# A change to a kernel

A Trainium2 kernel in Tile. Each change is traced through the code before it is run; then its result is given, and at the end why.

## The inputs

From the reference program:

~~~python
D_MODEL = 1024
BATCH = 1
SEQ = 1024
DEPTH = 1
A_HEADS = 4
A_HEAD_DIM = 64
A_WIDTH = A_HEADS * A_HEAD_DIM
IDX_HEADS = 4
IDX_DIM = 64
TOPK_MAX = 256
B_GROUPS = 4
B_WIDTH = 256
B_GROUP_DIM = B_WIDTH // B_GROUPS
CHUNK = 128
C_HEADS = 4
C_HEAD_DIM = 32
C_V_DIM = 2 * C_HEAD_DIM
C_WIDTH = C_HEADS * C_V_DIM
N_BRANCH = 3
D_FF = 4 * D_MODEL
Q_BLOCK = 128
EPS = 1e-6
NEG = -1e30
IN_SIZES = (
    A_WIDTH, A_WIDTH, A_WIDTH,
    IDX_HEADS * IDX_DIM, IDX_DIM, IDX_HEADS,
    2 * B_WIDTH,
    C_HEADS * 2 * C_HEAD_DIM,
    C_HEADS * 2 * C_HEAD_DIM,
    C_WIDTH,
    N_BRANCH * D_MODEL,
)
N_IN = sum(IN_SIZES)
kernel_name = "hybrid_dsa_gmlp_diffattn_gated"
_first_inputs = setup_inputs
_narrow_inputs = setup_inputs
~~~

The reference program's inputs, by name, type and shape:

~~~text
x: float32 [1, 1024, 1024]
attn_norm_g: float32 [1, 1024]
w_in: float32 [1, 1024, 5444]
idx_k_norm_g: float32 [1, 64]
idx_k_norm_b: float32 [1, 64]
sgu_norm_g: float32 [1, 256]
sgu_norm_b: float32 [1, 256]
sgu_w_s: float32 [1, 4, 128, 128]
sgu_b_s: float32 [1, 4, 128]
diff_lambda: float32 [1, 4, 32]
diff_subln_g: float32 [1, 64]
w_branch_a: float32 [1, 256, 1024]
w_branch_b: float32 [1, 256, 1024]
w_branch_c: float32 [1, 256, 1024]
w_out: float32 [1, 1024, 1024]
mlp_norm_g: float32 [1, 1024]
w_ff1: float32 [1, 1024, 4096]
w_ff2: float32 [1, 4096, 1024]
final_norm_g: float32 [1024]
~~~

## The kernel

This version passes the check below. Parts that the changes do not touch are left out, as marked.

~~~python
import math
from contextlib import ExitStack, nullcontext
import concourse.bass as bass
import concourse.tile as tile
from concourse import mybir
from concourse.masks import make_identity
F32 = mybir.dt.float32
F32R = mybir.dt.float32r
BF16 = mybir.dt.bfloat16
F16 = mybir.dt.float16
I32 = mybir.dt.int32
AF = mybir.ActivationFunctionType
ALU = mybir.AluOpType
P = 128
S = 1024
D = 1024
NT = S // P
KC = D // P
D_FF = 4096
TOPK = 256
EPS = 1e-6
NEG = -1e30
LAM_INIT = 0.8 - 0.6 * math.exp(0.0)
INT_MIN = -(2 ** 31)
INT_MAX = 2 ** 31 - 1
GELU_C = math.sqrt(2.0 / math.pi)
O_AQ, O_AK, O_AV, O_IQ, O_IK, O_B, O_CQ, O_CK, O_CV, O_G = (
    0, 256, 512, 768, 1024, 1092, 1604, 1860, 2116, 2372)
IKW = 68
def trunk_kernel(tc, x, attn_g, w_in, ikg, ikb, sgug, sgub, sguw, sgubs, dlam, dsub,
# ... lines 31 to 34 left out
    w_out, w_ff1, w_ff2, out = w_out[0], w_ff1[0], w_ff2[0], out[0]
    with ExitStack() as top:
        cst = top.enter_context(tc.tile_pool(name="cst", bufs=1, reuse_waits="tile"))
        bigctx = top.enter_context(ExitStack())
        wp = bigctx.enter_context(tc.tile_pool(name="wp", bufs=1, reuse_waits="tile", side="right"))
        big = bigctx.enter_context(tc.tile_pool(name="big", bufs=4, reuse_waits="tile", side="right"))
        dram = top.enter_context(tc.tile_pool(name="dram", bufs=1, space=bass.MemoryType.DRAM))
        def dma(dst, src):
            nc.sync.dma_start(dst, src)
        spool = [None]
        def small(shape, name, bufs=4, dtype=F32):
            return spool[0].tile(shape, dtype, name=name, tag=name, bufs=bufs)
        def hi(t):
            return t.bitcast(F32)
        def load_slab(pool, src, k0, c0, kc, nb, bufs):
            br, bh, bl = bufs
            shape = [P, kc, nb]
            sz = "%d" % (kc * nb)
            raw = pool.tile(shape, F32, name="wr", tag="wr" + sz, bufs=br)
            dma(raw, src[k0:k0 + kc * P, c0:c0 + nb].rearrange("(k p) n -> p k n", p=P))
            if bh:
                H = pool.tile(shape, F32R, name="wh", tag="wh" + sz, bufs=bh)
                L = pool.tile(shape, F32R, name="wl", tag="wl" + sz, bufs=bl)
            else:
                HL = pool.tile([P, 2, kc, nb], F32R, name="whl", tag="whl" + sz, bufs=bl)
                H, L = HL[:, 0], HL[:, 1]
            nc.scalar.copy(H, raw)
            nc.gpsimd.tensor_tensor(L, raw, hi(H), op=ALU.subtract)
            return H, L
        def mm(ps, pairs, gate=None):
            n = len(pairs)
            for i, (st, mv) in enumerate(pairs):
                with tc.issue_after(gate()) if gate else nullcontext():
                    nc.tensor.matmul(ps, st, mv, start=(i == 0), stop=(i == n - 1))
        def split_pairs(chunks):
            pairs = []
            for sh, sl, mh, ml in chunks:
                pairs += [(sh, mh), (sh, ml), (sl, mh)]
            return pairs
        W1 = (2, 3, 3)
        ident = cst.tile([P, P], F32, name="ident")
        make_identity(nc, ident)
        nhalf = cst.tile([P, 8], F32, name="nhalf")
        nc.vector.memset(nhalf, -0.5)
        def rstd_of(ms, shape, name):
            r = small(shape, name)
            nc.gpsimd.tensor_tensor(r, ms, nhalf[:, 0:shape[1]], op=ALU.pow)
            return r
        def rms_apply(xt, gbc, dst, junk):
            ssq = small([P, 1], "ssq")
            nc.scalar.activation(junk, xt, AF.Square, accum_out=ssq)
            ms = small([P, 1], "ms")
            nc.vector.tensor_scalar(ms, ssq, 1.0 / D, EPS, op0=ALU.mult, op1=ALU.add)
            r = rstd_of(ms, [P, 1], "rstd")
            return nc.vector.scalar_tensor_tensor(dst, xt, r, gbc, op0=ALU.mult, op1=ALU.mult)
        def to_T(hn, i, TH, TL, tpool):
            half, c = divmod(i, 4)
            for cg in range(2):
                tp = tpool.tile([P, 4, P], F32, name="tp", tag="tp")
                for k in range(4):
                    nc.tensor.transpose(tp[:, k, :], hn[:, (4 * cg + k) * P:(4 * cg + k + 1) * P], ident)
                dH = TH[half][:, 4 * cg:4 * cg + 4, c * P:(c + 1) * P]
                dL = TL[half][:, 4 * cg:4 * cg + 4, c * P:(c + 1) * P]
                nc.scalar.copy(dH, tp)
                nc.vector.tensor_tensor(dL, tp, hi(dH), op=ALU.subtract)
        def big_pair(name):
            Hs = [big.tile([P, 8, 512], F32R, name=name + "H", tag="big") for _ in range(2)]
            Ls = [big.tile([P, 8, 512], F32R, name=name + "L", tag="big") for _ in range(2)]
            return Hs, Ls
        t_g = {z: [dram.tile([P, S], F32, name="t_%s%d" % (z, j)) for j in range(8)] for z in "abc"}
        y_s = {z: [[dram.tile([P, S], F32, name="y_%s%d%d" % (z, l, c)) for c in range(2)] for l in range(2)]
               for z in "abc"}
        hH, hL = big_pair("h")
        with ExitStack() as ph:
            p1 = ph.enter_context(tc.tile_pool(name="p1", bufs=1, reuse_waits="tile"))
            spool[0] = p1
            pss = ph.enter_context(tc.tile_pool(name="pss", bufs=3, space=bass.MemoryType.PSUM))
            pst = ph.enter_context(tc.tile_pool(name="pst", bufs=2, space=bass.MemoryType.PSUM))
            pso = ph.enter_context(tc.tile_pool(name="pso", bufs=1, space=bass.MemoryType.PSUM))
            psm = ph.enter_context(tc.tile_pool(name="psm", bufs=2, space=bass.MemoryType.PSUM))
            def stk(name, dtype=F32R):
                return p1.tile([P, S], dtype, name=name, tag="stk", bufs=6)
            NE = 4
            def ebuf(name, dtype=F32):
                return p1.tile([P, S], dtype, name=name, tag="E", bufs=NE)
            def eu(name, dtype=F32):
                return p1.tile([P, 1088], dtype, name=name, tag="Eu", bufs=2)
            def ring(tag, bufs, n, dt=F32):
                def f(name, shape=(P, n), dtype=dt):
                    return p1.tile(list(shape), dtype, name=name, tag=tag, bufs=bufs)
                return f
# ... lines 126 to 132 left out
            YW = 2176
            def ybuf(name, dtype=F32R):
                return p1.tile([P, YW], dtype, name=name, tag="y", bufs=2)
            def mmps():
                return psm.tile([P, 512], F32, name="mm", tag="mm")
            def spsum():
                return pss.tile([P, 512], F32, name="S", tag="S")
            def load_cols(c0):
                return [load_slab(wp, w_in, 512 * i, c0, 4, 256, W1) for i in range(2)]
            def load_st(c0):
                return load_slab(wp, w_in, 0, c0, 8, P, W1)
            warm = pt("warm", dtype=BF16)
            nc.vector.memset(warm, 1.0)
            wps = pso.tile([P, 512], F32, name="O", tag="O")
            for _ in range(12):
                nc.tensor.matmul(wps, warm[:, 0:P], warm, start=True, stop=True)
            AHEAD = 2
            xts, normed = [], []
            g_bc = stk("g_bc", F32)
            for i in range(NT):
# ... lines 153 to 155 left out
                if i == 0:
# ... lines 157 to 162 left out
                    for s in range(2):
                        raw = wp.tile([P, 4, 256], F32, name="wr", tag="wr1024", bufs=W1[0])
# ... lines 165 to 181 left out
                to_T(xt, i, hH, hL, pst)
            def cols(slabs):
                return {k: (slabs[k // 4][0][:, k % 4, :], slabs[k // 4][1][:, k % 4, :]) for k in range(KC)}
            def tok_chunks(i, ws):
                half, c = divmod(i, 4)
                cs = slice(c * P, (c + 1) * P)
                return [(hH[half][:, k, cs], hL[half][:, k, cs]) + ws[k] for k in range(KC)]
            def tr_chunks(half, w, lo=0):
                H, L = w
                return [(H[:, k, :], L[:, k, :], hH[half][:, k, lo:512], hL[half][:, k, lo:512])
                        for k in range(KC)]
            vscr = {"c": dram.tile([4, P, 8, P], F32, name="cvs"), "a": dram.tile([4, P, 8, P], F32, name="avs")}
            def store_v(ps, key, i):
                vt = st2("vt", (P, 4, 2, 64), F32R)
                pv = ps[:, 0:256].rearrange("p (h e) -> p h e", h=4)
                nc.scalar.copy(vt[:, :, 0, :], pv)
                nc.vector.tensor_tensor(vt[:, :, 1, :], pv, hi(vt[:, :, 0, :]), op=ALU.subtract)
                dma(vscr[key].rearrange("h p k e -> p h k e")[:, :, i, :],
                    hi(vt).rearrange("p h l e -> p h (l e)"))
            ikn = sja("ikn", (P, NT, 64), F32)
            wh_sc = p1.tile([P, NT, 4], F32, name="wh_sc")
            mv = p1.tile([P, NT, 2], F32, name="ikmv")
# ... lines 204 to 213 left out
            cm = p1.tile([P, 2 * S], BF16, name="cm")
# ... lines 215 to 221 left out
            sg_bc = p1.tile([P, 256], F32, name="sg_bc")
            sb_bc = p1.tile([P, 256], F32, name="sb_bc")
            dma(sg_bc, sgug[0].partition_broadcast(P))
            dma(sb_bc, sgub[0].partition_broadcast(P))
            subg = p1.tile([P, 1], F32, name="subg")
# ... lines 227 to 231 left out
            neglam = p1.tile([P, 1], F32, name="neglam")
# ... lines 233 to 236 left out
            wT = p1.tile([P, 4, P], F32, name="wsT")
            tp = pst.tile([P, 4, P], F32, name="tp", tag="tp")
# ... lines 239 to 243 left out
            bsT = p1.tile([P, 4], F32, name="bsT")
            tp = pst.tile([P, 4, P], F32, name="tp", tag="tp")
# ... lines 246 to 257 left out
            for g in range(2):
                tp = pst.tile([P, 4, P], F32, name="tp", tag="tp")
# ... lines 260 to 266 left out
            def new_scr(name):
                return [[dram.tile([P, S], F32, name="%s%d%d" % (name, j, l)) for l in range(2)] for j in range(2)]
            def proj_T(c0, scr, lo0=0, gate=None):
                for jt in range(2):
                    w_ = load_st(c0 + jt * P)
                    for half in range(2):
# ... lines 273 to 276 left out
                        H = st2("stH", (P, 512), F32R)
                        L = st2("stL", (P, 512), F32R)
# ... lines 279 to 290 left out
            QT = list(range(2, NT))
# ... lines 292 to 295 left out
            def cmask(i, n):
                return cm[:, S - P * i:S - P * i + n]
            index_mm = []
            def index_head(h):
                j, r = divmod(h, 2)
                Q = stk("iQ")
# ... lines 302 to 326 left out
            M = {}
            NQ = len(QT)
            ON_ACT = (7, 6)
            thr = p1.tile([P, NQ], F32, name="selthr")
            def to_float(K, tag):
                t = small([P, NQ], "selt", 2, I32)
                f = small([P, NQ], tag, 2, I32)
                nc.vector.tensor_scalar(t, K, 31, INT_MAX, op0=ALU.arith_shift_right, op1=ALU.bitwise_and)
                nc.vector.tensor_tensor(f, K, t, op=ALU.bitwise_xor)
                return f
            def sjunk(i):
                return (sja if i in ON_ACT else sjd)("junk")
            def selection():
                for a, i in enumerate(QT):
                    nc.vector.memset(thr[:, a:a + 1], float(P * (i + 1) - TOPK * (2 if i in ON_ACT else 1)))
                K = small([P, NQ], "selK", 1, I32)
# ... lines 343 to 411 left out
            def pv_pair(Pt, j, V, finish):
                O = pso.tile([P, 256], F32, name="O", tag="O")
                last = 2 * j + 1
                for m_ in range(j + 1):
                    blocks = [(kt, q) for kt in (2 * m_, 2 * m_ + 1) for q in range(2) if kt <= 2 * j + q]
                    w = len(blocks) * P
                    tp = pst.tile([P, 4, P], F32, name="tp", tag="tp")
                    order = sorted(range(len(blocks)), key=lambda b: -blocks[b][1])
                    def tr(b):
                        kt, q = blocks[b]
                        return nc.tensor.transpose(tp[:, b, :], Pt[q][:, kt * P:(kt + 1) * P], ident)
# ... lines 423 to 427 left out
                    H = pt("ptH")
                    L = pt("ptL")
# ... lines 430 to 440 left out
            def softmax_tile(logits, n, mask, scale, name):
                E = ebuf(name)
# ... lines 443 to 456 left out
            def c_attention():
                o_s = [dram.tile([P, 4, 256], F32, name="o_s%d" % g) for g in range(2)]
                scale = 32.0 ** -0.5
                for h in range(4):
# ... lines 461 to 470 left out
                    V = stk("cV")
                    dma(hi(V), vscr["c"][h].rearrange("p k e -> p (k e)"))
                    for j in range(4):
# ... lines 474 to 479 left out
                                def logits(a, b, sub=sub, i=i):
                                    ps = spsum()[:, 0:b - a]
                                    nc.tensor.matmul(ps, Qs[sub][:, i * P:(i + 1) * P], Ks[sub][:, a:b],
                                                     start=True, stop=True)
                                    return ps
# ... lines 485 to 498 left out
                        def finish(O, lo, j=j, h=h, r1s=r1s):
                            oT = oa("oT", (64, 256))
                            nc.vector.tensor_tensor(oT, O[0:64, :], lo, op=ALU.add)
                            tp = pst.tile([P, 4, P], F32, name="tp", tag="tp")
                            for q in range(2):
                                nc.tensor.transpose(tp[:, q, 0:64], oT[:, q * P:(q + 1) * P], ident[0:64, 0:64])
                            ot = oa("ot", (P, 2, 64))
                            for q in range(2):
                                nc.scalar.activation(ot[:, q, :], tp[:, q, 0:64], AF.Copy, scale=r1s[q])
                            dma(o_s[j // 2][:, 2 * (j % 2):2 * (j % 2) + 2, h * 64:(h + 1) * 64], ot)
                        pv_pair(Pt, j, V, finish)
                        yield
                for g in range(2):
                    tps = [pst.tile([P, 4, P], F32, name="tp", tag="tp") for _ in range(2)]
# ... lines 513 to 537 left out
            def sgu():
                def gelu2(ps, dst):
                    sq = g1("gsq")
                    nc.scalar.activation(sq, ps, AF.Square)
                    nc.vector.tensor_scalar(sq, sq, 0.044715, 1.0, op0=ALU.mult, op1=ALU.add)
                    nc.vector.tensor_tensor(sq, sq, ps, op=ALU.mult)
                    nc.scalar.activation(sq, sq, AF.Tanh, scale=GELU_C)
                    nc.vector.scalar_tensor_tensor(dst, sq, 1.0, ps, op0=ALU.add, op1=ALU.mult)
                vs = cols(load_cols(O_B + 256))
                vn_s = [dram.tile([P, 4, 256], F32, name="vn_s%d" % g) for g in range(2)]
# ... lines 548 to 592 left out
            def proj_v(c0, key):
                slabs = cols(load_cols(c0))
                for i in range(NT):
                    ps = mmps()
                    mm(ps[:, 0:256], split_pairs(tok_chunks(i, slabs)))
                    store_v(ps, key, i)
                    yield
            def gate_tile(z, w_, half):
                ps = mmps()
                mm(ps, split_pairs(tr_chunks(half, w_)))
                t = st2("gt")
                nc.scalar.activation(t, ps, AF.Tanh, scale=0.5)
                return t
            def gate_weights(z, j):
                return load_st(O_G + "abc".index(z) * D + j * P)
            EARLY = 4
            def gates(z, n):
                for j in range(n):
                    w_ = gate_weights(z, j)
                    for half in range(2):
                        dma(t_g[z][j][:, half * 512:half * 512 + 512], gate_tile(z, w_, half))
                        yield
            def branch_weights(z, j):
                raw, bH, bL = g1("wr", (P, 2, P)), g1("wh", (P, 2, P), F32R), g1("wl", (P, 2, P), F32R)
                dma(raw, w_br[z][:, j * P:(j + 1) * P].rearrange("(k p) n -> p k n", p=P))
                nc.scalar.copy(bH, raw)
                nc.gpsimd.tensor_tensor(bL, raw, hi(bH), op=ALU.subtract)
                return bH, bL
            def branch_product(t, w_, y, hs):
                (bH, bL), (yH, yL) = w_, y
                ps = mmps()
                mm(ps, split_pairs([(bH[:, k, :], bL[:, k, :], yH[k][:, hs], yL[k][:, hs]) for k in range(2)]))
                nc.vector.scalar_tensor_tensor(t, t, 1.0, ps, op0=ALU.add, op1=ALU.mult)
            def load_y(z, tiles):
                for l in range(2):
                    for c in range(2):
                        dma(hi(tiles[l][c]), y_s[z][l][c])
                return tiles
# ... lines 631 to 657 left out
            def a_attention():
                scale = 64.0 ** -0.5
                for h in range(4):
# ... lines 661 to 668 left out
                    V = stk("aV")
# ... lines 670 to 675 left out
                            def logits(a, b, i=i):
                                ps = spsum()[:, 0:b - a]
                                nc.tensor.matmul(ps, Q[:, i * P:(i + 1) * P], K1[:, a:b], start=True, stop=False)
                                nc.tensor.matmul(ps, Q[0:64, i * P:(i + 1) * P], K2[0:64, a:b],
                                                 start=False, stop=True)
                                return ps
# ... lines 682 to 686 left out
                        def finish(O, lo, j=j, rs=rs, jq=jq):
                            yf = oa("yf", (64, 256))
                            yt = [oa("yt", (64, 256), F32R) for _ in range(2)]
                            nc.vector.tensor_tensor(yf, O[0:64, :], lo, op=ALU.add)
                            nc.scalar.copy(yt[0], yf)
                            nc.vector.tensor_tensor(yt[1], yf, hi(yt[0]), op=ALU.subtract)
                            for l in range(2):
                                dma(y_s["a"][l][jq][rs, j * 256:(j + 1) * 256], hi(yt[l]))
                        pv_pair(Pt, j, V, finish)
                        yield
            def chain(*gens):
                for g in gens:
                    yield from g
            done = set()
            def mark(name):
                done.add(name)
                return
                yield
            def zipped(*gens):
                gens = list(gens)
                while gens:
                    for g in list(gens):
                        if next(g, 0) == 0:
                            gens.remove(g)
                        else:
                            yield
            def step(g, n=1):
                for _ in range(n):
                    if next(g, 0) == 0:
                        return False
                return True
            def run_all(g):
                while next(g, 0) is None:
                    pass
            sel = selection()
            PER, count = 2, [0]
            def gate():
                count[0] += 1
                return index_mm[min(count[0] // PER, len(index_mm) - 1)]
# ... lines 726 to 752 left out
            for raw in raws:
                H, L = [ebuf(nm, F32R).rearrange("p (k n) -> p k n", k=2) for nm in ("waH", "waL")]
# ... lines 755 to 760 left out
            for j in range(8):
                for half in range(2):
# ... lines 763 to 772 left out
                    nc.scalar.activation(dH, t, AF.Copy, scale=0.5)
                    nc.vector.scalar_tensor_tensor(mL[half][:, j, :], t, 0.5, hi(dH), op0=ALU.mult, op1=ALU.subtract)
        with ExitStack() as ph:
            p2 = ph.enter_context(tc.tile_pool(name="p2", bufs=1, reuse_waits="tile"))
            spool[0] = p2
            psm = ph.enter_context(tc.tile_pool(name="psm2", bufs=6, space=bass.MemoryType.PSUM))
            pst = ph.enter_context(tc.tile_pool(name="pst2", bufs=2, space=bass.MemoryType.PSUM))
            def mmps():
                return psm.tile([P, 512], F32, name="mm2", tag="mm2")
            x3 = [p2.tile([P, D], F32, name="x3_%d" % i) for i in range(NT)]
            h2 = [p2.tile([P, 8, 512], F32R, name="h2H%d" % i) for i in range(2)]
            h2L = [p2.tile([P, 8, 512], F32R, name="h2L%d" % i) for i in range(2)]
            gm = p2.tile([P, D], F32, name="gm")
            for i in range(NT):
                dma(x3[i], x[i * P:(i + 1) * P, :])
            dma(gm, mlp_g[0].partition_broadcast(P))
            def wo_pairs(i, slab, k0):
                half, c = divmod(i, 4)
                cs = slice(c * P, (c + 1) * P)
                return split_pairs([(mH[half][:, k0 + k, cs], mL[half][:, k0 + k, cs],
                                     slab[0][:, k, :], slab[1][:, k, :]) for k in range(4)])
            for s in range(4):
                slabs = [load_slab(wp, w_out, 512 * i, s * 256, 4, 256, W1) for i in range(2)]
                banks = [mmps() if i < 6 else pst.tile([P, 512], F32, name="tp2", tag="tp")
                         for i in range(NT)] if s < 3 else None
                if s < 3:
                    for kh in range(2):
                        for i in range(NT):
                            ps = banks[i][:, 0:256]
                            prs = wo_pairs(i, slabs[kh], 4 * kh)
                            for n_, (st_, mv_) in enumerate(prs):
                                nc.tensor.matmul(ps, st_, mv_, start=(kh == 0 and n_ == 0),
                                                 stop=(kh == 1 and n_ == len(prs) - 1))
                for i in range(NT):
                    if s < 3:
                        ps = banks[i][:, 0:256]
                    else:
                        ps = mmps()[:, 0:256]
                        mm(ps, wo_pairs(i, slabs[0], 0) + wo_pairs(i, slabs[1], 4))
                    xs = x3[i][:, s * 256:(s + 1) * 256]
                    nc.vector.tensor_tensor(xs, xs, ps, op=ALU.add)
                    if s == 3:
                        hn = p2.tile([P, D], F32, name="hn", tag="hn", bufs=2)
                        rms_apply(x3[i], gm, hn, hn)
                        to_T(hn, i, h2, h2L, pst)
            first = [load_slab(wp, w_ff1, 512 * i, 0, 4, 256, W1) for i in range(2)]
            def ff1_pairs(slabs, jt, half):
                js = slice(jt * P, (jt + 1) * P)
                return split_pairs([(slabs[k // 4][0][:, k % 4, js], slabs[k // 4][1][:, k % 4, js],
                                     h2[half][:, k, :], h2L[half][:, k, :]) for k in range(KC)])
            ahead = {}
            for half in range(2):
                for jt in range(2):
                    ahead[half, jt] = mmps()
                    mm(ahead[half, jt], ff1_pairs(first, jt, half))
            bigctx.close()
            fp = ph.enter_context(tc.tile_pool(name="fp", bufs=1, reuse_waits="tile", side="right"))
            FG = 4
            NG = D_FF // (FG * P)
            WF = (3, 0, 5)
            for g in range(NG):
                aH = [fp.tile([P, FG, 512], F32R, name="aH", tag="aH", bufs=2) for _ in range(2)]
                aL = [fp.tile([P, FG, 512], F32R, name="aL", tag="aL", bufs=2) for _ in range(2)]
                for s in range(FG // 2):
                    started = g == 0 and s == 0
                    if not started:
                        slabs = [load_slab(fp, w_ff1, 512 * i, g * FG * P + s * 256, 4, 256, WF) for i in range(2)]
                    for half in range(2):
                        for jt in range(2):
                            f = 2 * s + jt
                            if started:
                                ps = ahead[half, jt]
                            else:
                                ps = mmps()
                                mm(ps, ff1_pairs(slabs, jt, half))
                            r = fp.tile([P, 512], F32, name="r", tag="r", bufs=2)
                            nc.scalar.activation(r, ps, AF.Relu)
                            nc.vector.tensor_tensor(r, r, r, op=ALU.mult)
                            dH = aH[half][:, f, :]
                            nc.scalar.copy(dH, r)
                            nc.vector.tensor_tensor(aL[half][:, f, :], r, hi(dH), op=ALU.subtract)
                last = g == NG - 1
                half_ms = []
                if last:
                    dma(gm, fin_g.partition_broadcast(P))
                for s in range(2):
                    slabs = [load_slab(fp, w_ff2, (g * FG + 2 * i) * P, s * 512, 2, 512, WF) for i in range(2)]
                    for i in range(NT):
                        half, c = divmod(i, 4)
                        cs = slice(c * P, (c + 1) * P)
                        ps = mmps()
                        mm(ps, split_pairs([(aH[half][:, k, cs], aL[half][:, k, cs],
                                             slabs[k // 2][0][:, k % 2, :], slabs[k // 2][1][:, k % 2, :])
                                            for k in range(FG)]))
                        xs = x3[i][:, s * 512:(s + 1) * 512]
                        nc.vector.tensor_tensor(xs, xs, ps, op=ALU.add)
                        if not last:
                            continue
                        gs = gm[:, s * 512:(s + 1) * 512]
                        t = p2.tile([P, D], F32, name="fin", tag="hn", bufs=2)
                        ssq = small([P, 1], "ssq%d" % s, NT)
                        nc.scalar.activation(t[:, 0:512], xs, AF.Square, accum_out=ssq)
                        if s == 0:
                            ms0 = small([P, 1], "ms0", NT)
                            nc.vector.tensor_scalar(ms0, ssq, 1.0 / D, EPS, op0=ALU.mult, op1=ALU.add)
                            half_ms.append(ms0)
                            nc.gpsimd.tensor_tensor(xs, xs, gs, op=ALU.mult)
                            continue
                        ms = small([P, 1], "ms")
                        nc.vector.scalar_tensor_tensor(ms, ssq, 1.0 / D, half_ms[i], op0=ALU.mult, op1=ALU.add)
                        xg = t[:, 512:D]
                        nc.vector.tensor_tensor(xg, xs, gs, op=ALU.mult)
                        r = rstd_of(ms, [P, 1], "rstd")
                        nc.scalar.activation(x3[i][:, 0:512], x3[i][:, 0:512], AF.Copy, scale=r)
                        nc.vector.tensor_scalar(xs, xg, r, None, op0=ALU.mult)
                        dma(out[i * P:(i + 1) * P, :], x3[i])
_INS = ["x", "attn_norm_g", "w_in", "idx_k_norm_g", "idx_k_norm_b", "sgu_norm_g", "sgu_norm_b", "sgu_w_s",
        "sgu_b_s", "diff_lambda", "diff_subln_g", "w_branch_a", "w_branch_b", "w_branch_c", "w_out",
        "mlp_norm_g", "w_ff1", "w_ff2", "final_norm_g"]
_OUTS = [((1, S, D), "float32")]
def kernel(**inputs):
# ... lines 894 to 900 left out
    for name in _INS:
        a = _np.ascontiguousarray(inputs[name])
        arrays[f"in_{name}_dram"] = a
        args.append(nc.dram_tensor(f"in_{name}_dram", a.shape, _mybir.dt.from_np(a.dtype), kind="ExternalInput").ap())
    for i, (shape, dtype) in enumerate(_OUTS):
        dt = _mybir.dt.from_np(_np.dtype(dtype))
        args.append(nc.dram_tensor(f"out_{i}_dram", shape, dt, kind="ExternalOutput").ap())
# ... lines 908 to 912 left out
~~~

## The check

Each version is built for the chip and then run in the instruction-level simulator with its race detector on. The run must end, and the outputs must be finite and agree with the reference within bounds. A version can fail by a data race, a semaphore race, a deadlock, NaN or inf, wrong values, a read of memory that it has not written, or a refusal by the build. The simulator fills memory that was never written with NaN and refuses most reads of bytes that still belong to an earlier tile. Tile gives a tile its slot at its first write; tiles of one tag take their slots in the order in which the code first writes them, while other ready work may be reordered; a deadlock over slots is found when the kernel is built.

## Change 1, to the kernel above

~~~diff
--- before.py
+++ after.py
@@ -772,120 +772,267 @@
                     dH = mH[half][:, j, :]
                     nc.scalar.activation(dH, t, AF.Copy, scale=0.5)
                     nc.vector.scalar_tensor_tensor(mL[half][:, j, :], t, 0.5, hi(dH), op0=ALU.mult, op1=ALU.subtract)
+        FF_PAIRS = D_FF // (2 * P)
+        a_s = {n: dram.tile([P, FF_PAIRS, 512], F32, name="a_s%d" % n) for n in range(1, 8)}
+        x3_s = [dram.tile([P, D], F32, name="x3_s%d" % i) for i in range(NT)]
         with ExitStack() as ph:
-            p2 = ph.enter_context(tc.tile_pool(name="p2", bufs=1, reuse_waits="tile"))
-            spool[0] = p2
-            psm = ph.enter_context(tc.tile_pool(name="psm2", bufs=6, space=bass.MemoryType.PSUM))
-            pst = ph.enter_context(tc.tile_pool(name="pst2", bufs=2, space=bass.MemoryType.PSUM))
-            def mmps():
-                return psm.tile([P, 512], F32, name="mm2", tag="mm2")
-            x3 = [p2.tile([P, D], F32, name="x3_%d" % i) for i in range(NT)]
-            h2 = [p2.tile([P, 8, 512], F32R, name="h2H%d" % i) for i in range(2)]
-            h2L = [p2.tile([P, 8, 512], F32R, name="h2L%d" % i) for i in range(2)]
-            gm = p2.tile([P, D], F32, name="gm")
+            pT = ph.enter_context(tc.tile_pool(name="pT", bufs=1, reuse_waits="tile"))
+            AT = [[pT.tile([P, 4, 512], F32, name="AT%d%d" % (h_, g_), tag="t8", bufs=4) for g_ in range(2)]
+                  for h_ in range(2)]
+            with ExitStack() as pw:
+                p2 = pw.enter_context(tc.tile_pool(name="p2", bufs=1, reuse_waits="tile"))
+                spool[0] = p2
+                psm = pw.enter_context(tc.tile_pool(name="psm2", bufs=6, space=bass.MemoryType.PSUM))
+                pst = pw.enter_context(tc.tile_pool(name="pst2", bufs=2, space=bass.MemoryType.PSUM))
+                def mmps():
+                    return psm.tile([P, 512], F32, name="mm2", tag="mm2")
+                x3 = [p2.tile([P, D], F32, name="x3_%d" % i) for i in range(NT)]
+                gm = p2.tile([P, D], F32, name="gm")
+                for i in range(NT):
+                    dma(x3[i], x[i * P:(i + 1) * P, :])
+                dma(gm, mlp_g[0].partition_broadcast(P))
+                def wo_pairs(i, slab, k0):
+                    half, c = divmod(i, 4)
+                    cs = slice(c * P, (c + 1) * P)
+                    return split_pairs([(mH[half][:, k0 + k, cs], mL[half][:, k0 + k, cs],
+                                         slab[0][:, k, :], slab[1][:, k, :]) for k in range(4)])
+                for s in range(4):
+                    slabs = [load_slab(wp, w_out, 512 * i, s * 256, 4, 256, W1) for i in range(2)]
+                    banks = [mmps() if i < 6 else pst.tile([P, 512], F32, name="tp2", tag="tp")
+                             for i in range(NT)] if s < 3 else None
+                    if s < 3:
+                        for kh in range(2):
+                            for i in range(NT):
+                                ps = banks[i][:, 0:256]
+                                prs = wo_pairs(i, slabs[kh], 4 * kh)
+                                for n_, (st_, mv_) in enumerate(prs):
+                                    nc.tensor.matmul(ps, st_, mv_, start=(kh == 0 and n_ == 0),
+                                                     stop=(kh == 1 and n_ == len(prs) - 1))
+                    for i in (range(NT) if s < 3 else (0, 4, 1, 5, 2, 6, 3, 7)):
+                        if s < 3:
+                            ps = banks[i][:, 0:256]
+                        else:
+                            ps = mmps()[:, 0:256]
+                            mm(ps, wo_pairs(i, slabs[0], 0) + wo_pairs(i, slabs[1], 4))
+                        xs = x3[i][:, s * 256:(s + 1) * 256]
+                        nc.vector.tensor_tensor(xs, xs, ps, op=ALU.add)
+                        if s == 3:
+                            dma(x3_s[i], x3[i])
+                            hn = p2.tile([P, D], F32, name="hn", tag="hn", bufs=2)
+                            rms_apply(x3[i], gm, hn, hn)
+                            half, c = divmod(i, 4)
+                            for cg in range(2):
+                                tp = pst.tile([P, 4, P], F32, name="tp", tag="tp")
+                                for k in range(4):
+                                    nc.tensor.transpose(tp[:, k, :], hn[:, (4 * cg + k) * P:(4 * cg + k + 1) * P],
+                                                        ident)
+                                dst = AT[half][cg][:, :, c * P:(c + 1) * P]
+                                if cg == 0:
+                                    nc.scalar.copy(dst, tp)
+                                else:
+                                    nc.vector.tensor_copy(dst, tp)
+            bigctx.close()
+            with ExitStack() as pa:
+                pA = pa.enter_context(tc.tile_pool(name="pA", bufs=1, reuse_waits="tile"))
+                pC = pa.enter_context(tc.tile_pool(name="pC", bufs=1, reuse_waits="tile", side="right"))
+                psA = pa.enter_context(tc.tile_pool(name="psA", bufs=8, space=bass.MemoryType.PSUM))
+                def bank():
+                    return psA.tile([P, 512], F32, name="ff", tag="ff")
+                def split(dst, src, eng, parts):
+                    n = src.shape[1]
+                    for a in range(0, n, n // parts):
+                        s_ = slice(a, a + n // parts)
+                        nc.scalar.copy(dst[:, 0, s_], src[:, s_])
+                        eng.tensor_tensor(dst[:, 1, s_], src[:, s_], hi(dst[:, 0, s_]), op=ALU.subtract)
+                (A11, A12), (A21, A22) = AT
+                tmpS = pA.tile([P, 4, 512], F32, name="tmpS", tag="wraw", bufs=2)
+                HS = {n: pC.tile([P, 2, 4, 512], F32R, name="HS%d" % n) for n in range(1, 8)}
+                def half_op(eng, dst, x_, y_, op):
+                    for a in (0, 2):
+                        eng.tensor_tensor(dst[:, a:a + 2], x_[:, a:a + 2], y_[:, a:a + 2], op=op)
+                def token_side():
+                    split(HS[1], A11, nc.vector, 4)
+                    half_op(nc.vector, tmpS, A21, A22, ALU.add)
+                    split(HS[5], tmpS, nc.vector, 2)
+                    half_op(nc.vector, A21, A11, A21, ALU.subtract)
+                    half_op(nc.vector, A11, tmpS, A11, ALU.subtract)
+                    split(HS[6], A11, nc.vector, 2)
+                    split(HS[2], A12, nc.gpsimd, 2)
+                    split(HS[7], A21, nc.vector, 2)
+                    split(HS[4], A22, nc.gpsimd, 2)
+                    half_op(nc.vector, tmpS, A12, A11, ALU.subtract)
+                    split(HS[3], tmpS, nc.vector, 2)
+                ORDER = (1, 5, 6, 2, 7, 4, 3)
+                def load_w1(dp):
+                    B = {}
+                    for kh in range(2):
+                        raw = pA.tile([P, 4, 512], F32, name="wraw", tag="wraw", bufs=2)
+                        dma(raw, w_ff1[512 * kh:512 * kh + 512, dp * 512:dp * 512 + 512]
+                            .rearrange("(k p) n -> p k n", p=P))
+                        rv = raw.rearrange("p k (j e n) -> p k j e n", j=2, e=2)
+                        for e in range(2):
+                            B[kh, e] = rv[:, :, :, e, :]
+                    return B
+                def weight_side(B):
+                    def out(src):
+                        W = pA.tile([P, 2, 4, 2, P], F32R, name="WS", tag="WS", bufs=3)
+                        nc.scalar.copy(W[:, 0], src)
+                        nc.gpsimd.tensor_tensor(W[:, 1], src, hi(W[:, 0]), op=ALU.subtract)
+                        return W
+                    T1 = pA.tile([P, 4, 2, P], F32, name="T1", tag="T1")
+                    T2 = pA.tile([P, 4, 2, P], F32, name="T2", tag="T2")
+                    yield out(B[0, 0])
+                    nc.vector.tensor_tensor(T1, B[0, 1], B[0, 0], op=ALU.subtract)
+                    yield out(T1)
+                    nc.vector.tensor_tensor(T2, B[1, 1], T1, op=ALU.subtract)
+                    yield out(T2)
+                    yield out(B[1, 0])
+                    nc.vector.tensor_tensor(B[0, 1], B[1, 1], B[0, 1], op=ALU.subtract)
+                    yield out(B[0, 1])
+                    nc.vector.tensor_tensor(B[1, 0], B[1, 0], T2, op=ALU.subtract)
+                    yield out(B[1, 0])
+                    yield out(B[1, 1])
+                def ev(name):
+                    return pA.tile([P, 512], F32, name=name, tag="ev", bufs=6)
+                def stream():
+                    for dp in range(FF_PAIRS // 2):
+                        B = load_w1(dp)
+                        for n, W in zip(ORDER, weight_side(B)):
+                            yield dp, n, W
+                ws = stream()
+                queue = [next(ws)]
+                token_side()
+                queue += [next(ws)]
+                st = [None, None]
+                for step_ in range(7 * FF_PAIRS // 2):
+                    nxt = next(ws, None)
+                    if nxt is not None:
+                        queue.append(nxt)
+                    dp, n, W = queue.pop(0)
+                    for j in range(2):
+                        if n == 1:
+                            st[j] = dict(a4=pT.tile([P, 4, 512], F32, name="a4", tag="t8", bufs=4),
+                                         b0=bank(), b2=None)
+                        q = st[j]
+                        if n == 5:
+                            q["b2"] = bank()
+                        ps = bank() if n == 2 else q["b2"] if n in (5, 3) else q["b0"]
+                        prs = split_pairs([(W[:, 0, k, j, :], W[:, 1, k, j, :],
+                                            HS[n][:, 0, k, :], HS[n][:, 1, k, :]) for k in range(4)])
+                        for m_, (s_, mv_) in enumerate(prs):
+                            nc.tensor.matmul(ps, s_, mv_, start=(n in (1, 5, 2) and m_ == 0), stop=(m_ == len(prs) - 1),
+                                             skip_group_check=True)
+                        def square(c, idx):
+                            nc.scalar.activation(c, c, AF.Relu)
+                            nc.scalar.activation(q["a4"][:, idx, :], c, AF.Square)
+                        if n in (1, 6, 7):
+                            t = ev("u")
+                            nc.scalar.copy(t, ps)
+                            q[n] = t
+                        if n == 2:
+                            nc.vector.tensor_tensor(q[1], q[1], ps, op=ALU.add)
+                            square(q[1], 0)
+                        elif n == 7:
+                            nc.vector.tensor_tensor(q[7], q[7], q["b2"], op=ALU.add)
+                            square(q[7], 3)
+                        elif n == 4:
+                            t = ev("c21")
+                            nc.scalar.activation(t, ps, AF.Relu)
+                            nc.scalar.activation(q["a4"][:, 2, :], t, AF.Square)
+                        elif n == 3:
+                            nc.vector.tensor_tensor(q[6], q[6], ps, op=ALU.add)
+                            square(q[6], 1)
+                            a4 = q["a4"]
+                            a11, a12, a21, a22 = [a4[:, x_, :] for x_ in range(4)]
+                            s4 = pT.tile([P, 4, 512], F32, name="s4", tag="t8", bufs=4)
+                            pair = 2 * dp + j
+                            nc.vector.tensor_tensor(s4[:, 0, :], a21, a22, op=ALU.add)
+                            nc.vector.tensor_tensor(s4[:, 1, :], s4[:, 0, :], a11, op=ALU.subtract)
+                            nc.vector.tensor_tensor(s4[:, 2, :], a11, a21, op=ALU.subtract)
+                            nc.vector.tensor_tensor(s4[:, 3, :], a12, s4[:, 1, :], op=ALU.subtract)
+                            for n_, src in ((1, a11), (2, a12), (4, a22), (5, s4[:, 0, :]), (6, s4[:, 1, :]),
+                                            (7, s4[:, 2, :]), (3, s4[:, 3, :])):
+                                dma(a_s[n_][:, pair, :], src)
+        with ExitStack() as ph:
+            pB = ph.enter_context(tc.tile_pool(name="pB", bufs=1, reuse_waits="tile"))
+            spool[0] = pB
+            psB = ph.enter_context(tc.tile_pool(name="psB", bufs=8, space=bass.MemoryType.PSUM))
+            x3 = [pB.tile([P, D], F32, name="x3b_%d" % i) for i in range(NT)]
+            gm = pB.tile([P, D], F32, name="gmb")
+            GROUPS = (3, 3, 3, 3, 3, 1)
+            GM = max(GROUPS)
+            ORDER = (1, 2, 6, 5, 7, 3, 4)
+            def wide(name, tag, bufs, G):
+                return pB.tile([P, GM, 512], F32, name=name, tag=tag, bufs=bufs)[:, 0:G]
+            def stream():
+                p0 = 0
+                for g, G in enumerate(GROUPS):
+                    B = {}
+                    for e in range(2):
+                        R = pB.tile([P, GM, 1024], F32, name="w2raw", tag="w2raw%d" % e)[:, 0:G]
+                        src = w_ff2[p0 * 2 * P:(p0 + G) * 2 * P, :].rearrange("(g e p) n -> e p g n", e=2, p=P)
+                        dma(R, src[e])
+                        for d_ in range(2):
+                            B[e, d_] = R[:, :, d_ * 512:(d_ + 1) * 512]
+                    T1, T2 = wide("T1b", "T1b", 1, G), wide("T2b", "T2b", 1, G)
+                    for n in ORDER:
+                        raw = wide("araw", "araw", 3, G)
+                        dma(raw, a_s[n][:, p0:p0 + G, :])
+                        if n == 6:
+                            nc.vector.tensor_tensor(T1, B[0, 1], B[0, 0], op=ALU.subtract)
+                            nc.vector.tensor_tensor(T2, B[1, 1], T1, op=ALU.subtract)
+                        elif n == 7:
+                            nc.vector.tensor_tensor(B[0, 1], B[1, 1], B[0, 1], op=ALU.subtract)
+                        elif n == 4:
+                            nc.vector.tensor_tensor(B[1, 0], B[1, 0], T2, op=ALU.subtract)
+                        src = {1: B[0, 0], 2: B[1, 0], 6: T2, 5: T1, 7: B[0, 1], 3: B[1, 1], 4: B[1, 0]}[n]
+                        both = []
+                        for nm, s_, eng in (("aS", raw, nc.vector), ("w2S", src, nc.gpsimd)):
+                            t = pB.tile([P, 2, GM, 512], F32R, name=nm, tag=nm, bufs=3)[:, :, 0:G]
+                            for i in range(G):
+                                nc.scalar.copy(t[:, 0, i], s_[:, i])
+                                eng.tensor_tensor(t[:, 1, i], s_[:, i], hi(t[:, 0, i]), op=ALU.subtract)
+                            both.append(t)
+                        yield g, G, n, both
+                    p0 += G
+            def final(i):
+                t = pB.tile([P, D], F32, name="fin", tag="fin", bufs=2)
+                rms_apply(x3[i], gm, x3[i], t)
+                dma(out[i * P:(i + 1) * P, :], x3[i])
+            ws = stream()
+            queue = [next(ws), next(ws)]
             for i in range(NT):
-                dma(x3[i], x[i * P:(i + 1) * P, :])
-            dma(gm, mlp_g[0].partition_broadcast(P))
-            def wo_pairs(i, slab, k0):
-                half, c = divmod(i, 4)
-                cs = slice(c * P, (c + 1) * P)
-                return split_pairs([(mH[half][:, k0 + k, cs], mL[half][:, k0 + k, cs],
-                                     slab[0][:, k, :], slab[1][:, k, :]) for k in range(4)])
-            for s in range(4):
-                slabs = [load_slab(wp, w_out, 512 * i, s * 256, 4, 256, W1) for i in range(2)]
-                banks = [mmps() if i < 6 else pst.tile([P, 512], F32, name="tp2", tag="tp")
-                         for i in range(NT)] if s < 3 else None
-                if s < 3:
-                    for kh in range(2):
-                        for i in range(NT):
-                            ps = banks[i][:, 0:256]
-                            prs = wo_pairs(i, slabs[kh], 4 * kh)
-                            for n_, (st_, mv_) in enumerate(prs):
-                                nc.tensor.matmul(ps, st_, mv_, start=(kh == 0 and n_ == 0),
-                                                 stop=(kh == 1 and n_ == len(prs) - 1))
-                for i in range(NT):
-                    if s < 3:
-                        ps = banks[i][:, 0:256]
+                dma(x3[i], x3_s[i])
+            dma(gm, fin_g.partition_broadcast(P))
+            b0, b2 = [None] * 4, [None] * 4
+            while queue:
+                nxt = next(ws, None)
+                if nxt is not None:
+                    queue.append(nxt)
+                g, G, n, (As, Bs) = queue.pop(0)
+                last = g == len(GROUPS) - 1
+                for c in range(4):
+                    if n in (1, 2, 5):
+                        ps = psB.tile([P, 512], F32, name="fo", tag="fo")
+                        if n == 1:
+                            b0[c] = ps
+                        elif n == 5:
+                            b2[c] = ps
                     else:
-                        ps = mmps()[:, 0:256]
-                        mm(ps, wo_pairs(i, slabs[0], 0) + wo_pairs(i, slabs[1], 4))
-                    xs = x3[i][:, s * 256:(s + 1) * 256]
+                        ps = b2[c] if n == 3 else b0[c]
+                    cs = slice(c * P, (c + 1) * P)
+                    prs = split_pairs([(As[:, 0, i, cs], As[:, 1, i, cs], Bs[:, 0, i, :], Bs[:, 1, i, :])
+                                       for i in range(G)])
+                    for m_, (s_, mv_) in enumerate(prs):
+                        nc.tensor.matmul(ps, s_, mv_, start=(n in (1, 2, 5) and m_ == 0), stop=(m_ == len(prs) - 1),
+                                         skip_group_check=True)
+                    t_, d_ = {1: (0, 0), 2: (0, 0), 6: (0, 1), 3: (0, 1), 5: (1, 1), 7: (1, 1), 4: (1, 0)}[n]
+                    xs = x3[4 * t_ + c][:, d_ * 512:(d_ + 1) * 512]
                     nc.vector.tensor_tensor(xs, xs, ps, op=ALU.add)
-                    if s == 3:
-                        hn = p2.tile([P, D], F32, name="hn", tag="hn", bufs=2)
-                        rms_apply(x3[i], gm, hn, hn)
-                        to_T(hn, i, h2, h2L, pst)
-            first = [load_slab(wp, w_ff1, 512 * i, 0, 4, 256, W1) for i in range(2)]
-            def ff1_pairs(slabs, jt, half):
-                js = slice(jt * P, (jt + 1) * P)
-                return split_pairs([(slabs[k // 4][0][:, k % 4, js], slabs[k // 4][1][:, k % 4, js],
-                                     h2[half][:, k, :], h2L[half][:, k, :]) for k in range(KC)])
-            ahead = {}
-            for half in range(2):
-                for jt in range(2):
-                    ahead[half, jt] = mmps()
-                    mm(ahead[half, jt], ff1_pairs(first, jt, half))
-            bigctx.close()
-            fp = ph.enter_context(tc.tile_pool(name="fp", bufs=1, reuse_waits="tile", side="right"))
-            FG = 4
-            NG = D_FF // (FG * P)
-            WF = (3, 0, 5)
-            for g in range(NG):
-                aH = [fp.tile([P, FG, 512], F32R, name="aH", tag="aH", bufs=2) for _ in range(2)]
-                aL = [fp.tile([P, FG, 512], F32R, name="aL", tag="aL", bufs=2) for _ in range(2)]
-                for s in range(FG // 2):
-                    started = g == 0 and s == 0
-                    if not started:
-                        slabs = [load_slab(fp, w_ff1, 512 * i, g * FG * P + s * 256, 4, 256, WF) for i in range(2)]
-                    for half in range(2):
-                        for jt in range(2):
-                            f = 2 * s + jt
-                            if started:
-                                ps = ahead[half, jt]
-                            else:
-                                ps = mmps()
-                                mm(ps, ff1_pairs(slabs, jt, half))
-                            r = fp.tile([P, 512], F32, name="r", tag="r", bufs=2)
-                            nc.scalar.activation(r, ps, AF.Relu)
-                            nc.vector.tensor_tensor(r, r, r, op=ALU.mult)
-                            dH = aH[half][:, f, :]
-                            nc.scalar.copy(dH, r)
-                            nc.vector.tensor_tensor(aL[half][:, f, :], r, hi(dH), op=ALU.subtract)
-                last = g == NG - 1
-                half_ms = []
-                if last:
-                    dma(gm, fin_g.partition_broadcast(P))
-                for s in range(2):
-                    slabs = [load_slab(fp, w_ff2, (g * FG + 2 * i) * P, s * 512, 2, 512, WF) for i in range(2)]
-                    for i in range(NT):
-                        half, c = divmod(i, 4)
-                        cs = slice(c * P, (c + 1) * P)
-                        ps = mmps()
-                        mm(ps, split_pairs([(aH[half][:, k, cs], aL[half][:, k, cs],
-                                             slabs[k // 2][0][:, k % 2, :], slabs[k // 2][1][:, k % 2, :])
-                                            for k in range(FG)]))
-                        xs = x3[i][:, s * 512:(s + 1) * 512]
-                        nc.vector.tensor_tensor(xs, xs, ps, op=ALU.add)
-                        if not last:
-                            continue
-                        gs = gm[:, s * 512:(s + 1) * 512]
-                        t = p2.tile([P, D], F32, name="fin", tag="hn", bufs=2)
-                        ssq = small([P, 1], "ssq%d" % s, NT)
-                        nc.scalar.activation(t[:, 0:512], xs, AF.Square, accum_out=ssq)
-                        if s == 0:
-                            ms0 = small([P, 1], "ms0", NT)
-                            nc.vector.tensor_scalar(ms0, ssq, 1.0 / D, EPS, op0=ALU.mult, op1=ALU.add)
-                            half_ms.append(ms0)
-                            nc.gpsimd.tensor_tensor(xs, xs, gs, op=ALU.mult)
-                            continue
-                        ms = small([P, 1], "ms")
-                        nc.vector.scalar_tensor_tensor(ms, ssq, 1.0 / D, half_ms[i], op0=ALU.mult, op1=ALU.add)
-                        xg = t[:, 512:D]
-                        nc.vector.tensor_tensor(xg, xs, gs, op=ALU.mult)
-                        r = rstd_of(ms, [P, 1], "rstd")
-                        nc.scalar.activation(x3[i][:, 0:512], x3[i][:, 0:512], AF.Copy, scale=r)
-                        nc.vector.tensor_scalar(xs, xg, r, None, op0=ALU.mult)
-                        dma(out[i * P:(i + 1) * P, :], x3[i])
+                    if last and n == 3:
+                        final(c)
+                    elif last and n == 4:
+                        final(4 + c)
 _INS = ["x", "attn_norm_g", "w_in", "idx_k_norm_g", "idx_k_norm_b", "sgu_norm_g", "sgu_norm_b", "sgu_w_s",
         "sgu_b_s", "diff_lambda", "diff_subln_g", "w_branch_a", "w_branch_b", "w_branch_c", "w_out",
         "mlp_norm_g", "w_ff1", "w_ff2", "final_norm_g"]
~~~

### Trace

**Step 1. The hunk, in order.**
- New DRAM tiles: `a_s[1..7]` [128,16,512] and `x3_s[0..7]` [128,1024].
- Pool `pT`: tag "t8", 4 slots, first holding the four `AT` tiles, later `a4` and `s4`.
- The w_out block moves into `pw`. The order at s=3 becomes 0,4,1,5,2,6,3,7. `x3` goes to DRAM, and the transposes go unsplit into `AT`.
- `bigctx.close()`, then pools `pA` (left), `pC` (right) and `psA` (8 banks). Tags are "wraw" 2, "WS" 3, "T1", "T2", "ev" 6, "ff" 8, plus `HS[1..7]`.
- `token_side`, `load_w1`, `weight_side` and the step loop form the first feed-forward product in seven block products, with results stored to `a_s`.
- Pool `pB` with `psB` does the second product in the same style, in row-pair groups 3,3,3,3,3,1, then `final`.

**Step 2. Space in the fullest phase of the hunk (pT + pA + pC).**
- `pT`: 4 × 8192 = 32768.
- `pA`: wraw 2 × 8192 = 16384; WS is 2·4·2·128·4 = 8192, times 3 = 24576; T1 + T2 = 8192; ev 6 × 2048 = 12288. Sum 61440.
- `pC`: 7 × 2·4·512·4 = 7 × 16384 = 114688.
- `cst`: ident 512 + nhalf 32 = 544.
- Total: 32768 + 61440 + 114688 + 544 = 209440 bytes. The Trainium skill, in its SBUF page, gives about 208 KiB usable. That leaves about 3400, barring `cst` tiles in lines left out. No overflow is shown.
- The `pw` phase: wp 32 KiB, big 64, pT 32, x3 32, gm 4, hn 8, about 172 KiB. The `pB` phase: 32 + 4 + 24 + 12 + 18 + 36 + 36 + 8 = 170 KiB. Both fit.

**Step 3. The `AT` writes.** Is every byte of `AT` written before `token_side` reads it? Each i writes columns `c * P:(c + 1) * P` of both cg tiles of its half. Eight i times two cg cover 4 tiles × 4 column blocks. The PSUM operands go to ScalarE and VectorE only. Covered.

**Step 4. Algebra of the first product.**
- `token_side`: S1 = A21+A22 into HS5; A21 := A11−A21 (S3); A11 := S1−A11 (S2) into HS6; HS2 = A12; HS7 = S3; HS4 = A22; HS3 = A12−S2. HS1 is split before A11 is overwritten.
- Weights: B11; T1 = B12−B11; T2 = B22−T1; B21; B22−B12; B21−T2; B22. Zipped with ORDER (1,5,6,2,7,4,3), each meets its partner.
- b0 runs P1, P1+P6, then +P7, then +P4 = C21. b2 runs P5, then +P3. C11 = P1+P2, C22 = (P1+P6+P7)+P5, C12 = (P1+P6)+P5+P3.
- At n=7, b2 is still P5, since n=3 comes later. Values agree. No other start falls in the banks of b0 or b2 between the pieces, so `has_written` stays set and the later pieces add.

**Step 5. Tag "wraw", by first writes.** Is `tmpS`, which shares two slots with `raw`, placed before the weights?
- Code: `tmpS = pA.tile(..., tag="wraw", bufs=2)`, which only creates it. The slot comes at the first write.
- `queue = [next(ws)]` comes before `token_side()`. That call runs `load_w1(0)`: kh=0 `dma(raw, ...)` is first write number 1 and kh=1 is number 2. Both slots are taken.
- The generator then stops at `yield out(B[0, 0])`, having traced one WS tile, W1.
- `token_side()` then reaches `half_op(nc.vector, tmpS, A21, A22, ALU.add)`. This is first write number 3 and needs raw0 or raw1 released.

**Step 6. When is a raw released?** It needs all its readers and writers.
- raw0 holds B[0,0] and B[0,1]. Its last accesses are the in-place `B[0, 1]` subtract and the fifth piece, `yield out(B[0, 1])`.
- raw1 holds B[1,0] and B[1,1]. It is used until the seventh piece, `yield out(B[1, 1])`, so it is released no earlier.
- So `tmpS` waits at least for the fifth WS tile to be filled from raw0.

**Step 7. Can the fifth WS tile be filled without `tmpS`?** WS has 3 slots.
- W1 (n=1), W2 (n=5) and W3 (n=6) take them. W1's matmuls read HS[1], which comes from A11 alone, so W1 can be released and W4 (n=2) takes its slot.
- W5 (n=7) needs one of W2, W3 or W4 released.
- W2's matmuls read HS[5], which is `split(HS[5], tmpS, ...)`. That waits on `tmpS`.
- W3's matmuls read HS[6], split from A11 after `A11 = tmpS - A11`. That also waits on `tmpS`.

**Step 8. The remaining exit, W4.** HS[2] is split from A12 alone, so the n=2 operands could be ready. Could its matmuls overtake?
- Their output is `bank()` of tag "ff". The first writes of that tag, in code order, are b0 j=0, b0 j=1 (n=1), b2 j=0, b2 j=1 (n=5), then the two n=2 banks.
- Tiles of one tag are first written in code order. The n=2 banks therefore wait behind the b2 banks, whose first write is the n=5 matmul, and that needs HS[5]. Having eight banks does not lift this order.
- W4 cannot be released either. The exit is shut.

**Step 9. The cycle.** `tmpS` first write → raw0 release → W5 filled → release of W2, W3 or W4 → n=5 matmul (directly, or through the "ff" order) → HS[5] → `tmpS`. Through raw1 the chain is longer and passes W5 as well. Reordering other ready work does not break it, because every edge is data, slot or same-tag order. It holds at dp=0, so no trip gets past it.

**Step 10. Other places, briefly.**
- "t8": first writes a4(0), a4(1), s4(0), s4(1) need `AT` releases, which `token_side` must supply. This adds further waiters on the cycle, but is no separate fault.
- "ev": the tiles copied at n=1, 6 and 7 number six, and q[1] is freed after n=2, before c21. Sound.
- Second product: C11 takes P1 and P2, b0 after n=6 goes to C12 and after 7 to C22, b2 (P5) to C22 and P5+P3 to C12; read literally, n=6's b0 adds P1+P6 to (0,1), n=5 adds P5 to (1,1), n=7 adds P1+P6+P7, n=3 adds P5+P3, n=4 adds C21. Correct.
- `final(c)` at n=3 has both halves of token tile c complete, and `final(4 + c)` at n=4 likewise. GROUPS sum to 16 = `FF_PAIRS`.
- GpSimd operands are all SBUF. No illegal operand is seen.

**Step 11. Forecast.** Algebra, coverage and space hold on the printed lines. The one fault is the "wraw" sharing: two weight loads take both slots before `tmpS`, and their release depends on products that need `tmpS`. It is certain on every schedule and met when slots are assigned at build. The forecast is a deadlock.

Verdict before the run: it deadlocks (chance of passing: 7 in 100).

### Result

The version deadlocked.

~~~text
DeadlockException: Deadlock detected!
Tile tmpS_9605 (needed by I-9630, InstTensorTensor from kernel.py::852) is waiting for a slot of tag 'wraw' of pool 'pA' (bufs=2); all of that tag's slots are held by wraw_9613, wraw_9615.
Tile WS_9732 (needed by I-9733, InstTensorCopy from kernel.py::879) is waiting for a slot of tag 'WS' (without tag= or offset=, a tile's tag is its name) of pool 'pA' (bufs=3); all of that tag's slots are held by WS_9663, WS_9667, WS_9702.
If the tiles on a line above must be live at the same time, raise bufs= for their tag or give some of them another tag.
  line 1055, in kernel: with _tile.TileContext(nc, schedule_with_timeline_sim=True) as tc:
~~~

## Trying a fix

Steps 5 to 9 found this fault: `tmpS_9605` lacks a "wraw" slot, both held by `wraw_9613` and `wraw_9615`, and `WS_9732` is the fifth piece behind three unreleased ones. The repair must first-write `tmpS` before the raws; about 3400 spare bytes cannot hold a third 8192-byte slot.

~~~diff
--- before.py
+++ after.py
@@ -901,6 +901,6 @@
                             yield dp, n, W
                 ws = stream()
+                token_side()
                 queue = [next(ws)]
-                token_side()
                 queue += [next(ws)]
                 st = [None, None]
~~~

`tmpS` takes the first "wraw" slot and the first raw the second. The other raw waits only for the split into `HS[3]`, which needs the `AT` tiles and no product, so the cycle is gone. No bytes are added. "WS", "ev", "ff" and "t8" were recounted and each drains in code order. What remains is left-out `cst` space, or a numeric or ordering fault that the deadlock hid. Chance of passing: 86 in 100.

The patched version passed the check.

The run confirms that the one moved line removes the deadlock and that no second fault follows; it does not show the patched version on a chip. The patch cures the fault for the check. It gives up loading both raws ahead of the token side: one now waits for `tmpS`. "The repair must first-write `tmpS` before the raws" is too strict: before the second raw suffices. No other place needs mending.

## Why change 1 failed

The check gives the rule that decides the case: a tile gets its slot at its first write, and tiles of one tag are first written in code order. Before the change, `load_slab` gave its raws tags such as "wr1024", shared only with other raw weights. In `load_slab` each raw was read only by its own copy and subtract. Its release could wait on products of earlier weights, through the slots of `H` and `L`, but on the printed lines none of those products needed a later tile of the raws' tag.

On a chip. The build stops while the instructions are being ordered, so no program exists and nothing reaches a chip.

The trace in hindsight. The forecast was right. Step 5 decided it by counting first writes of "wraw" in generator order, and steps 6 to 8 closed the loop through the fifth WS tile; the three held WS slots agree with that. Step 8's claim that n=2 could not overtake through "ff" rests on the stated same-tag order; the message names no bank, so it is consistent but not separately proved. Step 9 leads the release of W3 through the n=5 matmul, which is wrong: W3 is released by the n=6 matmuls, which read `HS[6]`, as step 7 says. That edge also ends at `tmpS`, so the cycle stands. The sums in step 2 recount to 209440 and about 3400, with `cst` tiles in left-out lines unseen. The algebra in steps 4 and 10 matches the code, and the patched version, which leaves it untouched, ran within bounds.

To carry over. When tiles share a tag, list their first writes in the order in which the code traces them, a generator's `next()` calls included. Wherever a first write finds every slot taken, check that one of the holders can be released without any work that needs the waiting tile, directly or through another slot.
